# A change to a kernel

A Trainium2 kernel in Tile for eight cores. Each change is traced through the code before it is run; then its result is given, and at the end why.

## The inputs

From the reference program:

~~~python
D_MODEL = 1024
BATCH = 1
SEQ = 512
DEPTH = 1
HEAD_DIM = 64
N_HEADS_SB = 8
N_HEADS_FOX = 8
D_SB = N_HEADS_SB * HEAD_DIM
D_FOX = N_HEADS_FOX * HEAD_DIM
D_MIX = D_SB + D_FOX
D_IN = 3 * D_SB + 3 * D_FOX + N_HEADS_FOX
D_FF = 2816
D_PLE = 256
BLOCK_Q = 128
EPS = 1e-6
FFN_RES_WEIGHT = 0.5
FORGET_BIAS_INIT = 3.0
kernel_name = "hybrid_stickbreak_fox_macaron_block"
_drawn_inputs = setup_float32
def setup_float32(seed: int = 0) -> dict:
    key = jax.random.key(0)
    ks = iter(jax.random.split(key, 32))
    def dense(shape, fan_in):
        return jax.random.normal(next(ks), (DEPTH,) + shape, jnp.float32) * (fan_in ** -0.5)
    def gain(dim):
        return 1.0 + 0.02 * jax.random.normal(next(ks), (DEPTH, dim), jnp.float32)
    inp = {}
    inp["x"] = jax.random.normal(next(ks), (BATCH, SEQ, D_MODEL), jnp.float32)
    inp["p"] = jax.random.normal(next(ks), (DEPTH, BATCH, SEQ, D_PLE), jnp.float32)
    inp["ffn1_pre_g"] = gain(D_MODEL)
    inp["ffn1_w_gate"] = dense((D_MODEL, D_FF), D_MODEL)
    inp["ffn1_w_up"] = dense((D_MODEL, D_FF), D_MODEL)
    inp["ffn1_w_down"] = dense((D_FF, D_MODEL), D_FF)
    inp["ffn1_post_g"] = gain(D_MODEL)
    inp["mix_pre_g"] = gain(D_MODEL)
    inp["w_in"] = dense((D_MODEL, D_IN), D_MODEL)
    inp["b_forget"] = FORGET_BIAS_INIT + 0.5 * jax.random.normal(next(ks), (DEPTH, N_HEADS_FOX), jnp.float32)
    inp["sb_group_g"] = gain(D_SB)
    inp["fox_group_g"] = gain(D_FOX)
    inp["w_out"] = dense((D_MIX, D_MODEL), D_MIX)
    inp["mix_post_g"] = gain(D_MODEL)
    inp["ffn2_pre_g"] = gain(D_MODEL)
    inp["ffn2_w_gate"] = dense((D_MODEL, D_FF), D_MODEL)
    inp["ffn2_w_up"] = dense((D_MODEL, D_FF), D_MODEL)
    inp["ffn2_w_down"] = dense((D_FF, D_MODEL), D_FF)
    inp["ffn2_post_g"] = gain(D_MODEL)
    inp["ple_pre_g"] = gain(D_MODEL)
    inp["w_ple_gate"] = dense((D_MODEL, D_MODEL), D_MODEL)
    inp["w_ple_proj"] = dense((D_PLE, D_MODEL), D_PLE)
    inp["ple_post_g"] = gain(D_MODEL)
    return inp
def setup_float32(seed=0):
    import zlib
    import numpy as np
    out = dict(_drawn_inputs(seed))
    spreads = {}
    factors = {'ffn1_pre_g': 3.938,
     'ffn1_post_g': 5.565,
     'mix_pre_g': 3.333,
     'sb_group_g': 23.919,
     'fox_group_g': 24.442,
     'mix_post_g': 12.32,
     'ffn2_pre_g': 24.019,
     'ffn2_post_g': 37.685,
     'ple_pre_g': 33.9,
     'ple_post_g': 24.111}
    for name, (base, spread) in spreads.items():
        noise = np.random.default_rng([zlib.crc32(name.encode()), seed]).standard_normal(out[name].shape)
        drawn = base * np.exp(spread * noise) if base else spread * noise
        out[name] = __import__('jax').numpy.asarray(drawn.astype(out[name].dtype))
    for name, factor in factors.items():
        out[name] = (out[name] * factor).astype(out[name].dtype)
    return out
def setup_inputs():
    return {k: jnp.asarray(v).astype(jnp.bfloat16) for k, v in setup_float32(0).items()}
~~~

## The kernel

This version passes the check below.

~~~python
import concourse.bass as bass
from concourse import mybir
from concourse.libnrt import PhysicalAddress, get_dma_mask_from_physical, logical_to_physical_core_id
AF = mybir.ActivationFunctionType
ALU = mybir.AluOpType
BF = mybir.dt.bfloat16
F16 = mybir.dt.float16
F32 = mybir.dt.float32
EPS = 1e-6
ACT_SCALE = 2.0 ** -6
NEG = -1.0e30
AGC = {1: ((0, 1), (1, 3), (3, 5), (5, 8)), 2: ((0, 1), (1, 4), (4, 8))}
RSC = ((0, 2), (2, 5), (5, 7), (7, 8))
LN_SET = "natural_log_exp_and_others"
def input_shard_spec():
    a = ("core_a", "core_b", "hbm")
    g = ("core_b", "hbm")
    spec = {
        "x": (None, "core_a", None),
        "p": (None, None, a, None),
        "b_forget": (None, a),
    }
    for n in ("ffn1", "ffn2"):
        spec[n + "_w_gate"] = (None, None, g)
        spec[n + "_w_up"] = (None, None, g)
        spec[n + "_w_down"] = (None, g, None)
    return spec
class Kernel:
    def __init__(self, tc, ins, outs, pool, pp):
        self.tc, self.nc, self.ins, self.out = tc, tc.nc, ins, outs[0]
        self.pool, self.pp = pool, pp
        self.n = 0
    def sb(self, shape, dt, name, tag=None):
        return self.pool.tile(shape, dt, name=name, tag=tag or name)
    def after(self, later, earlier):
        self.tc.add_manual_dep(
            later.ins,
            earlier.ins.name,
            mybir.DependencyInfo(mybir.DependencyClass.Sync, mybir.DependencyReason.DATA),
            reason="load order",
        )
    def mm(self, out, lhsT, rhs, start, stop, share=False):
        return self.nc.tensor.matmul(out, lhsT, rhs, start=start, stop=stop, skip_group_check=share)
    def buffers(self):
        sb = self.sb
        self.B = [self.pp.tile([128, 512], F32, name=f"bank{i}") for i in range(8)]
        self.rs = {}
        self.ag = {}
        for n in (1, 2):
            self.rs[n] = [sb([128, 4, b - a, 64], F16, f"rsin{n}_{a}") for a, b in RSC]
        self.ag[1] = [sb([128, b - a, 8, 64], F16, f"agin1_{a}") for a, b in AGC[1]]
        self.ag[2] = [sb([128, 4, b - a, 64], F16, f"agin2_{a}") for a, b in AGC[2]]
        self.oin = sb([128, 8, 64], F16, "oin")
        self.fin = [sb([128, 7, 256], BF, f"fin{i}") for i in range(2)]
    def shared(self):
        t = self.rs[1] + self.ag[1] + [self.oin] + self.ag[2] + self.rs[2] + self.fin
        return [x[:] for x in t]
    def consts(self):
        nc, sb = self.nc, self.sb
        g = nc.gpsimd
        self.identb = sb([128, 128], BF, "identb")
        self.ident = sb([128, 128], F16, "ident")
        self.onesb = sb([128, 128], BF, "onesb")
        self.blkb = sb([128, 128], BF, "blkb")
        self.eps = sb([128, 1], F32, "eps")
        self.epss = sb([128, 1], F32, "epss")
        self.un = sb([128, 128], F16, "un")
        self.negones = sb([128, 128], F16, "negones")
        self.masksb = sb([128, 128], BF, "masksb")
        self.maskfx = sb([128, 128], BF, "maskfx")
        self.tri = sb([128, 512], F16, "tri")
        self.one32 = sb([1, 1], F32, "one32")
        nc.vector.memset(self.one32[:], 1.0)
        v = nc.vector
        v.memset(self.eps[:], EPS)
        v.memset(self.epss[:], EPS * ACT_SCALE * ACT_SCALE)
        self.wrm = sb([128, 512], BF, "wrm")
        self.twosb = sb([128, 128], BF, "twosb")
        v.memset(self.onesb[:], 1.0)
        v.memset(self.wrm[:], 0.0)
        v.memset(self.ident[:], 1.0)
        v.memset(self.twosb[:], 2.0)
        def sel(t, base, mult, step, op, fill, n=128):
            g.affine_select(out=t, in_=t, pattern=[[step, n]], compare_op=op, fill=fill, base=base, channel_multiplier=mult)
        sel(self.ident[:], 0, 1, -1, ALU.is_equal, 0.0)
        v.tensor_copy(self.identb[:], self.ident[:])
    def consts_late(self):
        nc = self.nc
        g, v = nc.gpsimd, nc.vector
        def sel(t, base, mult, step, op, fill, n=128):
            g.affine_select(out=t, in_=t, pattern=[[step, n]], compare_op=op, fill=fill, base=base, channel_multiplier=mult)
        g.memset(self.un[:], -1.0)
        sel(self.un[:], 0, 1, -1, ALU.is_ge, 0.0)
        g.memset(self.negones[:], -1.0)
        g.memset(self.masksb[:], 0.0)
        sel(self.masksb[:], 0, -1, 1, ALU.is_gt, NEG)
        g.memset(self.maskfx[:], 0.0)
        sel(self.maskfx[:], 0, 1, -1, ALU.is_ge, NEG)
        g.memset(self.tri[:], 1.0)
        sel(self.tri[:], 0, -1, 1, ALU.is_ge, 0.0, 512)
        g.memset(self.blkb[:], 0.0)
        g.memset(self.blkb[0:64, 0:64], 1.0)
        g.memset(self.blkb[64:128, 64:128], 1.0)
    def load_first(self):
        nc, sb, ins = self.nc, self.sb, self.ins
        x = ins["x"]
        self.x = [sb([128, 1024], BF, f"x{i}", f"early{i}") for i in range(2)]
        self.gpre = sb([8, 128], BF, "gpre")
        self.wg, self.wu, self.wd = {}, {}, {}
        for c in (slice(0, 512), slice(512, 1024)):
            nc.sync.dma_start(out=self.x[0][:, c], in_=x[0, 0:128, c])
        nc.sync.dma_start(out=self.x[1][:], in_=x[0, 128:256, :])
        nc.sync.dma_start(out=self.gpre[:], in_=ins["ffn1_pre_g"][0, :].rearrange("(k p) -> k p", p=128))
        self.alloc_ffn(1)
        for j in range(4):
            self.load_gu(1, j)
    def alloc_ffn(self, n):
        self.wg[n] = [self.sb([128, 2, 704], BF, f"wg{n}_{j}", f"wg{j}") for j in range(4)]
        self.wu[n] = [self.sb([128, 2, 704], BF, f"wu{n}_{j}", f"wu{j}") for j in range(4)]
        self.wd[n] = self.sb([128, 6, 1024], BF, f"wd{n}", "wd")
    def load_gu(self, n, j, gate=True, up=True):
        r = slice(j * 256, (j + 1) * 256)
        for name, w, on in (("gate", self.wg, gate), ("up", self.wu, up)):
            if on:
                src = self.ins[f"ffn{n}_w_{name}"][0, r, :].rearrange("(k p) f -> p k f", p=128)
                self.nc.sync.dma_start(out=w[n][j][:], in_=src)
    def load_down(self, n, gate=None):
        nc = self.nc
        w = self.ins[f"ffn{n}_w_down"]
        def tiles(k, m):
            return nc.sync.dma_start(out=self.wd[n][:, k:m, :], in_=w[0, k * 128:m * 128, :].rearrange("(k p) f -> p k f", p=128))
        d = tiles(0, 3)
        if gate is not None:
            self.after(d, gate)
        for h in range(2):
            nc.sync.dma_start(out=self.wd[n][h * 64:h * 64 + 64, 5, :], in_=w[0, 640:704, :])
        tiles(3, 5)
    def load_small(self):
        nc, sb, ins = self.nc, self.sb, self.ins
        names = ["ffn1_post_g", "mix_pre_g", "mix_post_g", "ffn2_pre_g", "ffn2_post_g", "ple_pre_g"]
        self.gv = sb([56, 128], BF, "gv")
        for i, n in enumerate(names):
            nc.gpsimd.dma_start(out=self.gv[i * 8:(i + 1) * 8, :], in_=ins[n][0, :].rearrange("(k p) -> k p", p=128))
        nc.gpsimd.dma_start(out=self.gv[48:56, 0:64], in_=ins["sb_group_g"][0, :].rearrange("(k p) -> k p", p=64))
        nc.gpsimd.dma_start(out=self.gv[48:56, 64:128], in_=ins["fox_group_g"][0, :].rearrange("(k p) -> k p", p=64))
        self.bfg = sb([128, 1], BF, "bfg")
        nc.gpsimd.dma_start(out=self.bfg[:], in_=ins["b_forget"][0:1, 0:1].to_broadcast([128, 1]))
    def load_own(self):
        nc, sb = self.nc, self.sb
        self.xo = sb([64, 1024], BF, "xo")
        self.pid = nc.sync.partition_id()
        nc.sync.dma_start(out=self.xo[:], in_=self.ins["x"][0, bass.ds((self.pid % 4) * 64, 64), :])
    def load_win(self, part, gate=None):
        nc, sb, ins = self.nc, self.sb, self.ins
        w = ins["w_in"]
        if part == 0:
            self.wq = sb([128, 8, 385], BF, "wq")
        for s, b in list(enumerate((0, 3, 1, 4, 2, 5)))[part * 4:part * 4 + 4]:
            d = nc.sync.dma_start(
                out=self.wq[:, :, s * 64:(s + 1) * 64],
                in_=w[0, :, bass.ds(self.pid * 64 + b * 512, 64)].rearrange("(k p) f -> p k f", p=128),
            )
            if gate is not None:
                self.after(d, gate)
                gate = None
        if part == 1:
            nc.sync.dma_start(out=self.wq[:, :, 384:385], in_=w[0, :, bass.ds(self.pid + 3072, 1)].rearrange("(k p) f -> p k f", p=128))
    def load_wout(self, gate):
        nc = self.nc
        self.wo = self.sb([128, 8, 1024], BF, "wo")
        w = self.ins["w_out"]
        for h in range(2):
            for s in range(0, 8, 4):
                r = slice(h * 512 + s * 64, h * 512 + (s + 4) * 64)
                d = nc.sync.dma_start(
                    out=self.wo[h * 64:(h + 1) * 64, s:s + 4, :], in_=w[0, r, :].rearrange("(s p) n -> p s n", p=64)
                )
                if h == 0 and s == 0:
                    self.after(d, gate)
    def load_ple(self):
        nc, sb, ins = self.nc, self.sb, self.ins
        self.wpp = sb([128, 2, 1024], BF, "wpp")
        nc.sync.dma_start(out=self.wpp[:], in_=ins["w_ple_proj"][0].rearrange("(k p) f -> p k f", p=128))
        self.gpo = sb([128, 512], BF, "gpo")
        for h in range(2):
            nc.sync.dma_start(
                out=self.gpo[h * 64:(h + 1) * 64, :],
                in_=ins["ple_post_g"][0:1, h * 512:(h + 1) * 512].to_broadcast([64, 512]),
            )
    def load_pleg(self, ks, gate=None):
        nc, sb, ins = self.nc, self.sb, self.ins
        for k in ks:
            t = sb([128, 1024], BF, f"wpg{k}", f"early{k}")
            self.wpg.append(t)
            d = nc.sync.dma_start(out=t[:], in_=ins["w_ple_gate"][0, k * 128:(k + 1) * 128, :])
            if gate is not None:
                self.after(d, gate)
                gate = None
    def rstd(self, out, ss, scale, eps):
        nc = self.nc
        self.n += 1
        t = self.sb([128, ss.shape[1]], F32, f"ln{self.n}")
        nc.scalar.activation(t[:], ss, AF.Ln, bias=eps[:, 0:1], scale=scale)
        nc.scalar.activation(out, t[:], AF.Exp, scale=-0.5)
        return t
    def warm(self, n, bank, cols=512):
        for _ in range(n):
            self.mm(self.B[bank][:, 0:cols], self.onesb[:], self.wrm[:, 0:cols], True, True)
    def prenorm_x(self):
        self.hT = self.sb([128, 8, 256], F16, "hT")
        self.gp = self.sb([128, 8], F32, "gp")
        self.rb = self.sb([128, 2, 256], F32, "rb")
        self.rb5 = self.sb([128, 256], F32, "rb5")
        self.xst = {}
    def stat_x(self, i):
        nc = self.nc
        a = self.sb([128, 1], F32, f"ssa{i}")
        b = self.sb([128, 1], F32, f"ssb{i}")
        j = self.sb([128, 1024], BF, f"junk{i}", f"junk{i % 2}")
        nc.scalar.activation(j[:, 0:512], self.x[i][:, 0:512], AF.Square, accum_out=a[:])
        nc.vector.tensor_tensor_reduce(
            out=j[:, 512:1024], in0=self.x[i][:, 512:1024], in1=self.x[i][:, 512:1024], scale=1.0 / 1024, scalar=EPS,
            op0=ALU.mult, op1=ALU.add, accum_out=b[:],
        )
        self.xst[i] = (a, b)
    def rstd_x(self, bank):
        nc = self.nc
        t = [self.sb([128, 1], F32, f"lnx{i}") for i in range(2)]
        r = [self.sb([128, 1], F32, f"rx{i}") for i in range(2)]
        dg = self.sb([128, 256], F16, "dgx")
        for i in range(2):
            a, b = self.xst[i]
            nc.scalar.activation(t[i][:], a[:], AF.Ln, bias=b[:, 0:1], scale=1.0 / 1024)
        for i in range(2):
            nc.scalar.activation(r[i][:], t[i][:], AF.Exp, scale=-0.5)
        for i in range(2):
            nc.vector.tensor_scalar_mul(dg[:, i * 128:i * 128 + 128], self.ident[:], r[i][:])
        self.dgx, self.rbank = dg, self.B[bank][:, 0:256]
    def spread_x(self):
        act, c = self.nc.scalar, ACT_SCALE
        self.mm(self.rbank, self.onesb[:], self.dgx[:], True, True)
        act.copy(self.rb[:, 0, :], self.rbank)
        act.mul(self.rb[:, 1, :], self.rbank, c)
        act.copy(self.rb5[0:64, :], self.rbank[0:64, :])
        act.mul(self.rb5[64:128, :], self.rbank[64:128, :], c)
    XB = (6, 7, 5, 4)
    def trans_x(self, i):
        for k in range(8):
            c = k % 2 * 256 + i * 128
            self.mm(self.B[self.XB[k // 2]][:, c:c + 128], self.x[i][:, k * 128:(k + 1) * 128], self.identb[:], True, True)
    def evac_x(self, k):
        nc, st, c = self.nc, self.B[self.XB[k // 2]], k % 2 * 256
        if k // 2 % 2 == 0:
            nc.scalar.activation(self.hT[:, k, :], st[:, c:c + 256], AF.Copy, scale=self.gp[:, k:k + 1])
        else:
            nc.vector.tensor_scalar_mul(self.hT[:, k, :], st[:, c:c + 256], self.gp[:, k:k + 1])
    def gu(self, n, ks, rhs, ms=range(6), parts=(0, 1)):
        w = (self.wg[n], self.wu[n])
        for k in ks:
            for m in ms:
                b, j, kk = self.B[m], k // 2, k % 2
                for i in parts:
                    if m < 5:
                        self.ffn = self.mm(
                            b[:, i * 256:i * 256 + 256], w[i][j][:, kk, m * 128:m * 128 + 128], rhs(k), k == 0 and i == 0, k == 7, share=True
                        )
                    else:
                        self.mm(b[i * 64:i * 64 + 64, 0:256], w[i][j][:, kk, 640:704], rhs(k), k == 0, k == 7, share=True)
    def silu(self, n, m):
        nc, b = self.nc, self.B[m]
        s = self.sb([128, 256], F16, f"silu{n}_{m}", f"silu{m}")
        p = slice(0, 128) if m < 5 else slice(64, 128)
        if n == 1:
            t = self.sb([128, 512], F16, f"gu{m}", f"gu{(0, 1, 2, 0, 1, 3)[m]}")
            if m < 5:
                nc.vector.tensor_mul(t[:], b[:], self.rb[:].rearrange("p h t -> p (h t)"))
                b = t
            else:
                nc.vector.tensor_mul(t[:, 0:256], b[:, 0:256], self.rb5[:])
                b = t
        gate, up = (b[:, 0:256], b[:, 256:512]) if m < 5 else (b[0:64, 0:256], b[64:128, 0:256])
        nc.scalar.activation(s[p, :], gate, AF.Silu)
        def glu():
            a = self.act[n][m]
            if n == 1:
                nc.vector.tensor_mul(a[p, :], up, s[p, :])
            else:
                nc.vector.scalar_tensor_tensor(out=a[p, :], in0=up, scalar=ACT_SCALE, in1=s[p, :], op0=ALU.mult, op1=ALU.mult)
            if m == 5:
                nc.vector.tensor_copy(a[0:64, :], a[64:128, :])
        return glu
    DB = (6, 7, 5, 0, 1, 2, 3, 4)
    def down(self, n, cc, sem0, head, mid, late=None):
        nc, B = self.nc, self.B
        nd, nm = head
        def step(d, ms):
            for m in ms:
                p = slice(0, 128) if m < 5 else slice(64, 128) if d % 2 else slice(0, 64)
                self.mm(
                    B[self.DB[d]][:, 0:256], self.wd[n][p, m, d * 128:(d + 1) * 128], self.act[n][m][p, :], m == (0 if d < nd else 5), m == 4
                )
        def last(ms, b):
            for m in ms:
                p = slice(0, 128) if m < 5 else slice(64, 128)
                self.mm(
                    B[(4, 6)[b]][:, 0:128], self.wd[n][p, m, 896:1024], self.act[n][m][p, b * 128:b * 128 + 128], m == 5, m == 4
                )
        for d in range(nd):
            step(d, range(nm))
        for d in range(7):
            step(d, range(5, 6))
        last((5,), 0)
        sd, c, jobs = None, 0, []
        for d in range(8):
            if d < 7:
                step(d, range(nm if d < nd else 0, 5))
            else:
                last(range(5), 0)
                last((5, 0, 1, 2, 3, 4), 1)
            a, b = RSC[c]
            if d == a:
                sd = self.sb([128, 4, b - a, 64], F16, f"rsout{n}_{c}", f"rsout{c}")
            src, dst = B[self.DB[d]][:, 0:256].rearrange("p (s t) -> p s t", s=4), sd[:, :, d - a, :]
            if d == 7:
                nc.vector.tensor_copy(dst[:, 0:2], B[4][:, 0:128].rearrange("p (s t) -> p s t", s=2))
                self.sent = nc.scalar.copy(dst[:, 2:4], B[6][:, 0:128].rearrange("p (s t) -> p s t", s=2))
            elif d % 2 == 1:
                nc.scalar.copy(dst, src)
            else:
                nc.vector.tensor_copy(dst, src)
            if d == b - 1:
                jobs.append((self.rs[n][c], lambda q, t=sd: t[:, q], cc.sems[sem0 + c]))
                c += 1
                if c == 1:
                    self.exchange(cc, jobs)
                    jobs = []
            if d == 5:
                mid()
            if d == 6 and late is not None:
                late()
        self.exchange(cc, jobs)
    def exchange(self, cc, jobs):
        for arm in self.tc.SwitchCoreId([mybir.EngineType.Pool], n=512):
            rank = arm.logical % 8
            base, me = arm.logical - rank % 4, rank % 4
            phys = [logical_to_physical_core_id(base + q, arm.node_id_4, trn_type="TRN2") for q in range(4)]
            mask = [[get_dma_mask_from_physical(p, q) for q in phys] for p in phys]
            every = [m[0] & m[1] & m[2] & m[3] for m in mask]
            dst = [PhysicalAddress.from_phys(p, node_id=arm.node_id_4) for p in phys]
            for tile, src, sem in jobs:
                t = [
                    ([src(q)], [bass.Dst(tile[:, me], rid=dst[q].rid, pnc=dst[q].pnc, write_sem=sem.sem)]) for q in range(4)
                ]
                if every[me]:
                    cc.remote_dma_fused([bass.RemoteDMATransfer(dma_engine_mask=every[me], pieces=t)])
                else:
                    for q in range(4):
                        cc.remote_dma_fused([bass.RemoteDMATransfer(dma_engine_mask=mask[me][q], pieces=t[q:q + 1])])
            for tile, src, sem in jobs:
                cc.wait_inc(sem, sum(bin(every[q] or mask[q][me]).count("1") for q in range(4)), acquire=[tile[:]])
    def chain_begin(self, tag, sf, st, gpost, gpp, gsq, xy):
        sb = self.sb
        ch = dict(
            tag=tag, sf=sf, st=st, gpost=gpost, gpp=gpp, gsq=gsq, xy=xy,
            u=sb([128, 8, 64], F16, f"u{tag}"),
            sq=sb([128, 8, 64], BF, f"sq{tag}"),
            xu=sb([128, 8, 64], BF, f"xu{tag}"),
        )
        if gpp is not None:
            ch["ug"] = sb([128, 8, 64], F16, f"ug{tag}")
        return ch
    def scaled(self, out, f, g, k0, k1):
        n = k1 - k0
        k = slice(k0, k1)
        self.nc.vector.tensor_mul(out[:, k, :], f.rearrange("p (k t) -> p k t", k=n), g[:, k].unsqueeze(2).to_broadcast([128, n, 64]))
    def scaled_act(self, out, bank, g, k0, k1):
        for k in range(k0, k1):
            o = (k - k0) * 64
            self.nc.scalar.activation(out[:, k, :], bank[:, o:o + 64], AF.Copy, scale=g[:, k:k + 1])
    def chain_chunk(self, ch, f, k0, k1, late=False):
        nc = self.nc
        k = slice(k0, k1)
        fk = f.rearrange("p (k t) -> p k t", k=k1 - k0)
        if not late:
            nc.scalar.activation(ch["sq"][:, k, :], fk, AF.Square)
        if ch["gpp"] is None and 0 < k0 < 5:
            self.scaled(ch["u"], f, ch["gpost"], k0, k1)
        nc.vector.tensor_mul(ch["xu"][:, k, :], fk, ch["xy"][:, k, :])
        if ch["gpp"] is not None:
            self.scaled(ch["ug"], f, ch["gpp"], k0, k1)
        if late:
            return lambda: nc.scalar.activation(ch["sq"][:, k, :], fk, AF.Square)
    def sums_f(self, ch, k0, k1):
        for kk in range(k0, k1):
            self.mm(ch["sf"][:, 0:64], self.onesb[:], ch["sq"][:, kk, :], kk == 0, kk == 7)
    def sums_s(self, ch, k0, k1):
        st = ch["st"]
        for kk in range(k0, k1):
            self.mm(st[:, 64:128], ch["gsq"][:, kk:kk + 1].to_broadcast([128, 128]), ch["sq"][:, kk, :], kk == 0, kk == 7, share=True)
        for kk in range(k0, k1):
            self.mm(st[:, 128:192], self.twosb[:], ch["xu"][:, kk, :], False, kk == 7, share=True)
    def chain_end(self, ch, eps, xg, s0, send, early=None):
        nc, sb, tag, st = self.nc, self.sb, ch["tag"], ch["st"]
        v = nc.vector
        r = sb([128, 64], F16, f"r{tag}")
        rr = sb([128, 64], F32, f"rr{tag}")
        ln = self.rstd(r[:], ch["sf"][:, 0:64], 1.0 / 1024, eps)
        nc.scalar.activation(rr[:], ln[:], AF.Exp, scale=-1.0)
        if early is not None:
            early()
        q = [sb([128, 64], F32, f"q{tag}{i}") for i in range(4)]
        w = sb([128, 8, 64], F16, f"w{tag}")
        def wr(a, b):
            v.tensor_mul(w[:, a:b, :], ch["ug"][:, a:b, :], r[:].unsqueeze(1).to_broadcast([128, b - a, 64]))
        pieces = AGC[int(tag[1] != "1") + 1]
        m = pieces[-1][0]
        def add(a, b):
            v.tensor_add(w[:, a:b, :], w[:, a:b, :], xg[:, a:b, :])
        v.tensor_mul(q[1][:], st[:, 128:192], r[:])
        v.tensor_mul(q[0][:], st[:, 64:128], rr[:])
        v.tensor_add(q[2][:], q[1][:], s0[:])
        wr(0, 1)
        v.tensor_add(q[3][:], q[0][:], q[2][:])
        wr(1, m)
        r1 = sb([128, 64], F16, f"rn{tag}")
        self.rstd(r1[:], q[3][:], 1.0 / 1024, self.eps)
        add(0, m)
        wr(m, 8)
        h = sb([128, 8, 64], F16, f"h{tag}")
        for i, (a, b) in enumerate(pieces):
            if a == m:
                add(m, 8)
            v.tensor_mul(h[:, a:b, :], w[:, a:b, :], r1[:].unsqueeze(1).to_broadcast([128, b - a, 64]))
            send(i, h[:, a:b, :])
        return r, q[3]
    def chain_x(self, ch, r, x):
        nc, sb, tag = self.nc, self.sb, ch["tag"]
        v = nc.vector
        t = sb([128, 8, 64], F16, f"t{tag}")
        xn = sb([128, 8, 64], F32, f"x{tag}")
        v.tensor_mul(t[:], ch["u"][:], r[:].unsqueeze(1).to_broadcast([128, 8, 64]))
        v.tensor_add(xn[:], t[:], x[:])
        return xn
    def times(self, name, x, g, scale=1.0):
        t = self.sb([128, 8, 64], F16, name)
        self.nc.vector.scalar_tensor_tensor(
            out=t[:], in0=x[:], scalar=scale, in1=g.unsqueeze(2).to_broadcast([128, 8, 64]), op0=ALU.mult, op1=ALU.mult
        )
        return t
    def scale_pleg(self, g, ks):
        self.wpgs = [t[:].bitcast(F16) for t in self.wpg]
        for k in ks:
            self.nc.vector.tensor_scalar_mul(self.wpgs[k], self.wpg[k][:], g[:, k:k + 1])
    def gate_mm(self, out, src, ks, c0=0, c1=512):
        for k in ks:
            for h in range(2):
                self.mm(
                    out[h * 64:(h + 1) * 64, 0:c1 - c0], src[:, k, :], self.wpgs[k][:, h * 512 + c0:h * 512 + c1], k == 0, k == 7, share=True
                )
    def back(self, src, dst):
        for k in range(8):
            h = k // 4
            self.mm(dst[h * 64:(h + 1) * 64, (k % 4) * 128:(k % 4 + 1) * 128], src[:, k, :], self.ident[:], True, True)
    def reduce_first(self, n):
        v, t, w = self.nc.vector, self.rs[n][0], RSC[0][1] * 64
        s = self.sb([128, 4, w], F32, f"fsum{n}", "rb")
        p = [t[:, R, :, :].rearrange("p k t -> p (k t)") for R in range(4)]
        v.tensor_add(s[:, 0, :], p[0], p[1])
        v.tensor_add(s[:, 1, :], p[2], p[3])
        v.tensor_add(s[:, 2, :], s[:, 0, :], s[:, 1, :])
        return s[:, 2, :]
    def reduce_rs(self, n, c, bank):
        a, b = RSC[c]
        w = (b - a) * 64
        for R in range(4):
            i = self.mm(self.B[bank][:, 0:w], self.ident[:], self.rs[n][c][:, R, :, :], R == 0, R == 3)
            if R == 0:
                self.reduced = i
        return self.B[bank][:, 0:w]
    def gather(self, cc, i, src, sem):
        k = cc.remote_dma_broadcast_einops(self.ag[1][i][:], src, remote_sem=cc.sems[sem], repeat="R p k t -> S p k R t")
        cc.wait_inc(cc.sems[sem], k, acquire=[self.ag[1][i][:]])
    def hk(self, n, k):
        for i, (a, b) in enumerate(AGC[n]):
            if a <= k < b:
                if n == 2:
                    return self.ag[2][i][:, :, k - a, :]
                return self.ag[n][i][:, k - a, :, :].rearrange("p r t -> p (r t)")
    def qkv(self, scale):
        nc, B, sb = self.nc, self.B, self.sb
        def qk(k):
            h = self.hk(1, k)
            self.mm(B[0][:], self.wq[:, k, 0:128], h, k == 0, k == 7)
            self.mm(B[1][:], self.wq[:, k, 128:256], h, k == 0, k == 7)
        def vf(k):
            h = self.hk(1, k)
            for i in range(4):
                bank, o = B[2 + i // 2], (i % 2) * 129
                first = k == 0 and i % 2 == 0
                self.mm(bank[:, o:o + 129], h[:, i * 128:(i + 1) * 128], self.wq[:, k, 256:385], first, k == 7, share=True)
        for k in range(4):
            qk(k)
            vf(k)
        for k in range(4, 8):
            qk(k)
        for k in range(4, 7):
            vf(k)
        self.q = q = sb([128, 512], F16, "q")
        self.k = k = sb([128, 512], F16, "k")
        self.v = v = sb([128, 4, 128], F16, "v")
        for c in (slice(256, 512), slice(0, 256)):
            nc.vector.tensor_scalar_mul(q[:, c], B[0][:, c], 0.125)
            nc.scalar.copy(k[:, c], B[1][:, c])
        scale()
        self.z = z = [B[4][:, 0:512], B[5][:, 0:384], B[6][:, 0:256], B[6][:, 256:384]]
        self.L = L = [B[1][:, 384:512], B[2][:, 0:256], B[1][:, 0:384], B[0][:, 0:512]]
        def zqk(j):
            self.mm(z[j], k[0:64, j * 128:(j + 1) * 128], q[0:64, j * 128:512], j != 3, False, share=True)
        def lqk(i):
            self.mm(L[i], q[64:128, i * 128:(i + 1) * 128], k[64:128, 0:(i + 1) * 128], i != 0, False, share=True)
        def lmask(i):
            self.mm(L[i][:, i * 128:(i + 1) * 128], self.identb[:], self.maskfx[:], False, True, share=True)
        def zmask(j):
            self.mm(z[j][:, 0:128], self.identb[:], self.masksb[:], False, False, share=True)
        for j, i in ((2, 3), (3, 2)):
            zqk(j)
            lqk(i)
        zmask(3)
        zmask(2)
        vf(7)
        zqk(1)
        lqk(0)
        zqk(0)
        zmask(1)
        zmask(0)
        self.sp = sp = [sb([128, 512 - j * 128], F16, f"sp{j}") for j in range(4)]
        spf = sb([128, 4], F16, "spf")
        fv = [B[2 + i][:, 0:258].rearrange("p (i c) -> p i c", i=2) for i in range(2)]
        nc.scalar.activation(sp[3][:], z[3], AF.Softplus)
        for i in range(2):
            nc.scalar.activation(spf[:, 2 * i:2 * i + 2], fv[i][:, :, 128], AF.Softplus, bias=self.negb[:], scale=-1.0)
        for j in (2, 1, 0):
            nc.scalar.activation(sp[j][:], z[j], AF.Softplus)
        for i in range(2):
            nc.vector.tensor_copy(v[:, 2 * i:2 * i + 2, :], fv[i][:, :, 0:128])
        nc.scalar.preload_act_table_set(LN_SET)
        for i in range(4):
            self.mm(
                B[7][:, i * 128:512], spf[:, i:i + 1].to_broadcast([128, 128]), self.tri[:, 0:512 - i * 128], i == 0, i == 3
            )
        for i in (3, 2, 0):
            lmask(i)
        lqk(1)
        lmask(1)
    def attention(self, gate):
        nc, B, sb = self.nc, self.B, self.sb
        v, z, L, sp = self.v, self.z, self.L, self.sp
        cb = sb([128, 512], F32, "cb")
        nc.vector.tensor_copy(cb[:], B[7][:])
        for j in (3, 2, 1, 0):
            for jj in range(3, j, -1):
                self.mm(z[j][:, (jj - j) * 128:], self.negones[:], sp[jj][:], False, False, share=True)
            self.mm(z[j], self.un[:], sp[j][:], False, True, share=True)
        nl, nm, P, ssum = [None] * 4, [None] * 4, [None] * 4, [None] * 4
        for i in (3, 2, 1, 0):
            w = (i + 1) * 128
            nl[i] = sb([128, w], F32, f"nl{i}")
            nm[i] = sb([128, 1], F32, f"nm{i}")
            nc.vector.tensor_tensor_reduce(
                out=nl[i][:], in0=L[i], in1=cb[:, 0:w], scale=-1.0, scalar=3.0e38, op0=ALU.add, op1=ALU.min, accum_out=nm[i][:]
            )
        dg, rc = {}, {}
        a = [sb([128, 512 - j * 128], F16, f"a{j}") for j in range(4)]
        def aexp(j):
            nc.scalar.activation(a[j][:], z[j], AF.Exp)
        for i in (3, 2, 1, 0):
            w = (i + 1) * 128
            P[i] = sb([128, w], F16, f"P{i}")
            ssum[i] = sb([128, 1], F32, f"ssum{i}")
            nc.scalar.activation(P[i][:], nl[i][:], AF.Exp, bias=nm[i][:], scale=-1.0, accum_out=ssum[i][:])
        for j in (3, 2, 1, 0):
            aexp(j)
        T = [B[0][:, 0:128], *L[1:]]
        osb, ofx = (B[1][0:64, 0:256], B[5][0:64, 0:256]), (B[6][64:128, 0:256], B[7][64:128, 0:256])
        so = sb([128, 8, 64], F16, "so")
        PT = sb([128, 4, 512], F16, "PT")
        def norm(*ii):
            for i in ii:
                rc[i] = sb([128, 1], F32, f"rc{i}")
                nc.vector.reciprocal(rc[i][:], ssum[i][:])
            for i in ii:
                dg[i] = sb([128, 128], F16, f"dg{i}")
                nc.vector.tensor_scalar_mul(dg[i][:], self.ident[:], rc[i][:])
                for j in range(i + 1):
                    self.mm(T[i][:, j * 128:(j + 1) * 128], P[i][:, j * 128:(j + 1) * 128], dg[i][:], True, True)
        def back(i, eng):
            src = T[i].rearrange("p (j c) -> p j c", c=128)
            dst = PT[:, 0:i + 1, i * 128:(i + 1) * 128]
            if eng is nc.scalar:
                nc.scalar.copy(dst, src)
            else:
                nc.vector.tensor_copy(dst, src)
        def pv(i):
            for j in range(i + 1):
                self.mm(ofx[i // 2][:, i % 2 * 128:i % 2 * 128 + 128], v[:, j, 64:128], PT[:, j, i * 128:(i + 1) * 128], j == 0, j == i)
        gate(range(0, 4))
        norm(3)
        gate(range(4, 5))
        norm(2)
        back(3, nc.vector)
        def av(j, n):
            lo = max(j * 128, n * 256)
            self.mm(osb[n][:, lo - n * 256:256], v[:, j, 0:64], a[j][:, lo - j * 128:(n + 1) * 256 - j * 128], j == n * 2 + 1, j == 0, share=True)
        gate(range(5, 6))
        norm(1, 0)
        pv(3)
        back(2, nc.vector)
        for j in (3, 2, 1):
            av(j, 1)
        back(1, nc.scalar)
        back(0, nc.vector)
        pv(2)
        av(0, 1)
        av(1, 0)
        av(0, 0)
        nc.vector.tensor_copy(so[64:128, 4:8].rearrange("p s t -> p (s t)"), ofx[1])
        for n in (1, 0):
            nc.scalar.copy(so[0:64, n * 4:n * 4 + 4].rearrange("p s t -> p (s t)"), osb[n])
        pv(1)
        pv(0)
        self.sent = nc.vector.tensor_copy(so[64:128, 0:4].rearrange("p s t -> p (s t)"), ofx[0])
        return so
    def group_norm(self):
        nc, B, sb = self.nc, self.B, self.sb
        ss = B[7][:, 0:64]
        sq = sb([128, 8, 64], BF, "sqo")
        w = sb([128, 8, 64], F16, "wo_")
        nc.scalar.activation(sq[:, 0:3, :], self.oin[:, 0:3, :], AF.Square)
        nc.vector.tensor_mul(sq[:, 3:8, :], self.oin[:, 3:8, :], self.oin[:, 3:8, :])
        for kk in (0, 1, 2, 3, 4, 5, 6, 7):
            self.mm(ss, self.blkb[:], sq[:, kk, :], kk == 0, kk == 7)
        nc.vector.tensor_mul(w[:], self.oin[:], self.gg.unsqueeze(2).to_broadcast([128, 8, 64]))
        r = sb([128, 64], F16, "ro")
        self.rstd(r[:], ss, 1.0 / 512, self.eps)
        mg = sb([128, 8, 64], F16, "mg")
        for h in range(2):
            k = slice(h * 4, h * 4 + 4)
            nc.vector.tensor_mul(mg[:, k, :], w[:, k, :], r[:].unsqueeze(1).to_broadcast([128, 4, 64]))
        self.mg = mg
    def mix_out(self, c, bank):
        m = self.B[bank][:, 0:128]
        for dd in range(2):
            d = c * 2 + dd
            for s in range(8):
                self.mm(
                    m[:, dd * 64:dd * 64 + 64], self.wo[:, s, d * 128:(d + 1) * 128], self.mg[:, s, :],
                    s == 0 and dd == 0, s == 7, share=True,
                )
        return m
    def run(self, cc):
        nc, B, sb = self.nc, self.B, self.sb
        A, V = nc.scalar, nc.vector
        self.act = {n: [sb([128, 256], F16, f"act{n}_{m}", f"act{m}") for m in range(6)] for n in (1, 2)}
        self.load_first()
        nc.scalar.preload_act_table_set(LN_SET)
        self.consts()
        self.load_small()
        self.prenorm_x()
        self.load_own()
        self.load_down(1)
        self.load_win(0)
        self.wpg = []
        self.warm(3, 0)
        self.warm(1, 0, 256)
        self.trans_x(0)
        self.stat_x(0)
        self.warm(1, 0, 384)
        self.mm(B[1][:, 0:8], self.gpre[:], self.identb[0:8, 0:8], True, True)
        V.tensor_copy(self.gp[:], B[1][:, 0:8])
        self.trans_x(1)
        self.warm(1, 0, 256)
        for k in (0, 2, 1, 3, 4, 6, 5, 7):
            self.evac_x(k)
        self.stat_x(1)
        self.rstd_x(6)
        nc.scalar.preload_act_table(AF.Silu)
        self.consts_late()
        def h1(k):
            return self.hT[:, k, :]
        for ks, ms in (((0, 1), range(4)), ((0, 1), (4,)), ((2, 3), range(5))):
            for part in range(2):
                self.gu(1, ks, h1, ms, (part,))
        self.spread_x()
        self.gu(1, range(4), h1, (5,))
        for part in range(2):
            self.gu(1, (4, 5), h1, range(3), (part,))
        self.gu(1, (6, 7), h1, range(3), (0,))
        gt = sb([128, 56], F32, "gt")
        xT = sb([128, 8, 64], BF, "xT")
        xsq = sb([128, 8, 64], BF, "xsq")
        s0 = sb([128, 64], F32, "s0")
        xp = B[6][:].rearrange("p (k t) -> p k t", k=8)
        glu = None
        for m in (0, 1, 2, 5, 3, 4):
            if m < 3:
                self.gu(1, (6, 7), h1, (m,), (1,))
            else:
                self.gu(1, range(4, 8), h1, (m,))
            last, glu = glu, self.silu(1, m)
            if last is not None:
                last()
            if m == 2:
                self.mm(B[7][:, 0:56], self.gv[:], self.identb[0:56, 0:56], True, True)
                for k in range(8):
                    self.mm(xp[:, k, :], self.xo[:, k * 128:(k + 1) * 128], self.identb[0:64, 0:64], k == 0, k == 7, share=True)
                A.copy(gt[:], B[7][:, 0:56])
                A.copy(xT[:], xp)
        glu()
        A.activation(xsq[:], xT[:], AF.Square)
        self.gg = gt[:, 48:56]
        g1post, gmpre, gmpost, g2pre, g2post, gppre = (gt[:, i * 8:(i + 1) * 8] for i in range(6))
        for t in (g1post, g2post):
            V.tensor_scalar_mul(t, t, 0.5)
        gpp = [sb([128, 8], F32, f"gpp{i}") for i in range(2)]
        for t, a, b in zip(gpp, (g1post, gmpost), (gmpre, g2pre)):
            V.tensor_mul(t[:], a, b)
        gph = sb([128, 8], F32, "gph")
        V.tensor_scalar_mul(gph[:], gppre, 0.5)
        gs = sb([128, 56], BF, "gs")
        V.tensor_mul(gs[:], gt[:], gt[:])
        self.negb = sb([128, 1], F32, "negb")
        V.tensor_scalar_mul(self.negb[:], self.bfg[:], -1.0)
        xy = sb([128, 8, 64], F16, "xy0")
        nc.gpsimd.tensor_mul(xy[:], xT[:], g1post.unsqueeze(2).to_broadcast([128, 8, 64]))
        xg = sb([128, 8, 64], F16, "xg0")
        nc.gpsimd.tensor_mul(xg[:], xT[:], gmpre.unsqueeze(2).to_broadcast([128, 8, 64]))
        nc.scalar.preload_act_table_set(LN_SET)
        redb = (6, 0, 1, 7)
        ch = self.chain_begin("f1", B[2], B[3], g1post, gpp[0], gs[:, 0:8], xy)
        def piece(n, c, ch=ch, redb=redb, late=False):
            f = ch["first"] if c == 0 else self.reduce_rs(n, c, redb[c])
            return self.chain_chunk(ch, f, *RSC[c], late=late)
        def first(n, ch=ch):
            ch["first"] = self.reduce_first(n)
        self.down(1, cc, 0, (4, 3), lambda: first(1))
        piece(1, 0)
        self.load_win(1, self.sent)
        self.load_pleg(range(2))
        for k in range(8):
            self.mm(B[5][:, 0:64], self.onesb[:], xsq[:, k, :], k == 0, k == 7)
        A.copy(s0[:], B[5][:, 0:64])
        piece(1, 1)
        piece(1, 2)
        self.sums_f(ch, 0, 5)
        piece(1, 3)
        self.sums_f(ch, 5, 8)
        self.sums_s(ch, 0, 8)
        self.warm(11, 4)
        r, s0 = self.chain_end(ch, self.epss, xg, s0, lambda i, h: self.gather(cc, i, h, 4 + i))
        for c in range(4):
            f = ch["first"] if c == 0 else B[redb[c]][:, 0:(RSC[c][1] - RSC[c][0]) * 64]
            self.scaled(ch["u"], f, g1post, *RSC[c])
        gate = nc.scalar.preload_act_table(AF.Softplus)
        x1 = self.chain_x(ch, r, xT)
        x16 = sb([128, 8, 64], F16, "x16")
        nc.scalar.copy(x16[:], x1[:])
        xg = self.times("xg1", x1, g2pre)
        xy = self.times("xy1", x1, gmpost)
        self.load_pleg(range(2, 8), gate)
        self.scale_pleg(gph, range(2))
        self.qkv(lambda: self.scale_pleg(gph, range(2, 6)))
        self.alloc_ffn(2)
        self.load_wout(gate)
        self.load_gu(2, 0)
        so = self.attention(lambda ks: self.gate_mm(B[3], x16, ks))
        self.scale_pleg(gph, range(6, 8))
        self.warm(4, 0)
        self.gate_mm(B[3], x16, range(6, 8))
        k = cc.remote_dma_broadcast_einops(self.oin[:], so[:], remote_sem=cc.sems[8], rearrange="R p S t -> S p R t")
        cc.wait_inc(cc.sems[8], k, acquire=[self.oin[:]])
        self.prow = sb([64, 256], BF, "prow")
        self.after(nc.sync.dma_start(out=self.prow[:], in_=self.ins["p"][0, 0, :, :]), self.sent)
        for j in range(1, 4):
            self.load_gu(2, j)
        pas = sb([128, 512], F32, "pas", "junk1")
        x2T = sb([128, 512], F32, "x2T", "junk0")
        self.group_norm()
        A.copy(pas[:], B[3][:])
        self.back(x16, B[1])
        A.copy(x2T[:], B[1][:])
        ch = self.chain_begin("m2", B[0], B[1], gmpost, gpp[1], gs[:, 16:24], xy)
        mb = (4, 5, 2, 3)
        for c in range(4):
            m = self.mix_out(c, mb[c])
            self.chain_chunk(ch, m, c * 2, c * 2 + 2)
            if c > 1:
                self.scaled_act(ch["u"], B[mb[c - 2]], gmpost, c * 2 - 4, c * 2 - 2)
        self.sums_f(ch, 0, 8)
        self.sums_s(ch, 0, 8)
        jobs = []
        r, s2 = self.chain_end(
            ch, self.eps, xg, s0, lambda i, h: jobs.append((self.ag[2][i], lambda q, h=h: h, cc.sems[9 + i])),
            lambda: [self.scaled_act(ch["u"], B[mb[c]], gmpost, c * 2, c * 2 + 2) for c in (2, 3)],
        )
        self.exchange(cc, jobs)
        pT = sb([128, 2, 64], BF, "pT")
        for j in range(2):
            self.mm(B[7][:, j * 64:j * 64 + 64], self.prow[:, j * 128:(j + 1) * 128], self.identb[0:64, 0:64], True, True)
        A.mul(pT[:], B[7][:, 0:128].rearrange("p (j t) -> p j t", j=2), 0.5)
        self.gate_mm(B[6], ch["u"], range(6))
        for h in range(2):
            self.mm(B[2][h * 64:(h + 1) * 64, 0:1], r[0:1, :], self.ident[0:1, 0:1], True, True, share=True)
            self.mm(B[2][h * 64:(h + 1) * 64, 1:2], s2[0:1, :], self.one32[0:1, 0:1], False, True, share=True)
        rs2 = sb([128, 2], F32, "rs2T")
        self.back(ch["u"], B[7])
        self.gate_mm(B[6], ch["u"], range(6, 8))
        A.copy(rs2[:], B[2][:, 0:2])
        nc.scalar.preload_act_table(AF.Silu)
        x2 = self.chain_x(ch, r, x1)
        xy = self.times("xy2", x2, g2post)
        V.scalar_tensor_tensor(out=pas[:], in0=B[6][:], scalar=rs2[:, 0:1], in1=pas[:], op0=ALU.mult, op1=ALU.add)
        V.scalar_tensor_tensor(out=x2T[:], in0=B[7][:], scalar=rs2[:, 0:1], in1=x2T[:], op0=ALU.mult, op1=ALU.add)
        s2T = sb([128, 1], F32, "s2T")
        V.tensor_scalar(out=s2T[:], in0=rs2[:, 1:2], scalar1=1.0 / 1024, scalar2=EPS, op0=ALU.mult, op1=ALU.add)
        def h2(k):
            return self.hk(2, k)
        self.gu(2, (0, 1), h2, range(5))
        self.load_down(2, self.ffn)
        self.load_ple()
        self.gu(2, (2, 3), h2, range(5))
        self.gu(2, range(8), h2, (5,))
        self.silu(2, 5)()
        for m in range(5):
            self.gu(2, (4, 5, 6, 7), h2, (m,))
            self.silu(2, m)()
        nc.scalar.preload_act_table_set("exp_and_others")
        ch = self.chain_begin("f3", None, None, g2post, None, None, xy)
        redb2 = (6, 0, 4, 2)
        st2 = sb([128, 8, 2], BF, "st2")
        V.memset(st2[:], 1.0 / 1024)
        V.tensor_scalar_mul(st2[:, :, 1], gs[:, 32:40], 1.0 / 1024)
        two = sb([128, 1], BF, "two")
        V.memset(two[:], 2.0 / 1024)
        mhalf = sb([128, 1], F32, "mhalf")
        V.memset(mhalf[:], -0.5)
        self.down(2, cc, 12, (2, 4), lambda: first(2, ch), lambda: self.scaled(ch["u"], ch["first"], g2post, *RSC[0]))
        piece(2, 0, ch, redb2)
        pb, ut, st, s1p, ppg = (B[3], B[5]), B[0], B[1], B[7], B[6]
        H = [slice(h * 256, h * 256 + 256) for h in range(2)]
        def gates(a, b, hs=(0, 1)):
            for h in hs:
                self.gate_mm(pb[h], ch["u"], range(a, b), H[h].start, H[h].stop)
        def rpow(out, ms):
            nc.gpsimd.tensor_tensor(out=out, in0=ms, in1=mhalf[:], op=ALU.pow)
        def sums(a, b):
            for k in range(a, b):
                for h in range(2):
                    o = st[h * 64:(h + 1) * 64]
                    self.mm(o[:, 0:2], ch["sq"][:, k, :], st2[:, k, :], k == 0, k == 7, share=True)
            for k in range(a, b):
                for h in range(2):
                    o = s1p[h * 64:(h + 1) * 64]
                    self.mm(o[:, 0:1], ch["xu"][:, k, :], two[:], k == 0, k == 7, share=True)
        piece(2, 1, ch, redb2)
        gates(0, 2)
        sq = piece(2, 2, ch, redb2, late=True)
        piece(2, 3, ch, redb2)
        sq()
        for c in (2, 3):
            self.scaled_act(ch["u"], B[redb2[c]], g2post, *RSC[c])
        sums(0, 5)
        gates(2, 3)
        sums(5, 8)
        gates(3, 8, (0,))
        gates(3, 8, (1,))
        self.back(ch["u"], ut)
        for j in range(2):
            for h in range(2):
                self.mm(
                    ppg[h * 64:(h + 1) * 64, :], pT[:, j, :], self.wpp[:, j, h * 512:(h + 1) * 512], j == 0, j == 1, share=True
                )
        sm = sb([128, 1], F32, "smp")
        sc = sb([128, 2], F32, "scp")
        V.tensor_scalar_add(sm[:], st[:, 0:1], EPS * ACT_SCALE * ACT_SCALE)
        V.tensor_copy(sc[:, 0:1], st[:, 1:2])
        V.tensor_copy(sc[:, 1:2], s1p[:, 0:1])
        r = sb([128, 1], F32, "rf3")
        rpow(r[:], sm[:])
        q = [sb([128, 1], F32, f"qp{i}") for i in range(2)]
        V.scalar_tensor_tensor(out=q[0][:], in0=sc[:, 0:1], scalar=r[:], in1=sc[:, 1:2], op0=ALU.mult, op1=ALU.add)
        V.scalar_tensor_tensor(out=q[1][:], in0=q[0][:], scalar=r[:], in1=s2T[:], op0=ALU.mult, op1=ALU.add)
        r3 = sb([128, 1], F32, "r3p")
        rpow(r3[:], q[1][:])
        ty = sb([128, 2, 512], F32, "ty", "hT")
        xe = sb([128, 2, 512], F32, "xe")
        t, y, x3, e = ty[:, 0, :], ty[:, 1, :], xe[:, 0, :], xe[:, 1, :]
        for h, c in enumerate(H):
            V.scalar_tensor_tensor(out=t[:, c], in0=pb[h][:, 0:256], scalar=r[:], in1=pas[:, c], op0=ALU.mult, op1=ALU.add)
            nc.scalar.activation(y[:, c], t[:, c], AF.Tanh, scale=r3[:])
        ej = sb([128, 512], F32, "ej", "junk1")
        e2 = sb([128, 512], BF, "e2")
        es = sb([128, 2], F32, "es2")
        def x3_half(c):
            V.scalar_tensor_tensor(out=x3[:, c], in0=ut[:, c], scalar=r[:], in1=x2T[:, c], op0=ALU.mult, op1=ALU.add)
        x3_half(H[0])
        for h, c in enumerate(H):
            V.scalar_tensor_tensor(out=e[:, c], in0=y[:, c], scalar=1.0, in1=ppg[:, c], op0=ALU.add, op1=ALU.mult)
        nc.scalar.activation(e2[:, H[0]], e[:, H[0]], AF.Square, scale=1.0 / 32, accum_out=es[:, 0:1])
        nc.gpsimd.tensor_mul(ej[:, H[0]], e[:, H[0]], self.gpo[:, H[0]])
        V.tensor_tensor_reduce(
            out=e2[:, H[1]], in0=e[:, H[1]], in1=e[:, H[1]], scale=1.0 / 1024, scalar=es[:, 0:1], op0=ALU.mult, op1=ALU.add, accum_out=es[:, 1:2]
        )
        em = sb([128, 1], F32, "em")
        cross = [(slice(h * 64, h * 64 + 64), slice(64 - h * 64, 128 - h * 64)) for h in range(2)]
        for a, b in cross:
            V.scalar_tensor_tensor(out=em[a, :], in0=es[b, 1:2], scalar=EPS, in1=es[a, 1:2], op0=ALU.add, op1=ALU.add)
        re = sb([128, 1], F32, "re")
        rpow(re[:], em[:])
        x3_half(H[1])
        V.tensor_mul(ej[:, H[1]], e[:, H[1]], self.gpo[:, H[1]])
        fo = sb([128, 512], BF, "fo")
        for c in H:
            V.scalar_tensor_tensor(out=fo[:, c], in0=ej[:, c], scalar=re[:], in1=x3[:, c], op0=ALU.mult, op1=ALU.add)
        self.collect(cc, fo, H)
    def collect(self, cc, fo, H):
        nc, tc = self.nc, self.tc
        T = mybir.EngineType
        pieces = [(t, c, h) for t, c in zip(self.fin, H) for h in range(2)]
        for arm in tc.SwitchCoreId([T.Pool, T.SP, T.Activation], n=512):
            rank = arm.logical % 8
            base = arm.logical - rank
            phys = [logical_to_physical_core_id(base + q, arm.node_id_4, trn_type="TRN2") for q in range(8)]
            lanes = [get_dma_mask_from_physical(p, phys[0]) for p in phys]
            dst = PhysicalAddress.from_phys(phys[0], node_id=arm.node_id_4)
            for (t, c, h), sem in zip(pieces, cc.sems[16:20]):
                p = slice(h * 64, h * 64 + 64)
                if rank:
                    cc.remote_dma(t[p, rank - 1, :], fo[p, c], remote_sem=sem, pid=dst.pnc, routing_id=dst.rid, dma_engine_mask=lanes[rank])
            if rank == 0:
                for eng, h in ((nc.sync, 0), (nc.scalar, 1)):
                    eng.dma_start(out=self.out[0, 0:64, h * 512:h * 512 + 512], in_=fo[h * 64:h * 64 + 64, :])
                for i, ((t, c, h), sem) in enumerate(zip(pieces, cc.sems[16:20])):
                    p = slice(h * 64, h * 64 + 64)
                    cc.wait_inc(sem, sum(bin(m).count("1") for m in lanes[1:]), acquire=[t[p]])
                    (nc.sync, nc.scalar)[i % 2].dma_start(
                        out=self.out[0, 64:512, h * 512 + c.start:h * 512 + c.stop].rearrange("(r t) c -> t r c", t=64), in_=t[p]
                    )
def kernel(tc, ins, outs):
    with tc.sbuf_pool(name="sb", bufs=1) as pool, tc.psum_pool(name="ps", bufs=1) as pp:
        k = Kernel(tc, ins, outs, pool, pp)
        k.buffers()
        with tc.manual_schedule():
            with tc.collective(replica_groups=[list(range(8))], shared_outs=k.shared(), sems=20) as cc:
                k.run(cc)
~~~

## The check

Each version is built for the chip and then run in the instruction-level simulator with its race detector on. The run must end, and the outputs must be finite and agree with the reference within bounds. A version can fail by a data race, a semaphore race, a deadlock, NaN or inf, wrong values, a read of memory that it has not written, or a refusal by the build. The simulator fills memory that was never written with NaN and refuses most reads of bytes that still belong to an earlier tile. Tile gives a tile its slot at its first write; tiles of one tag take their slots in the order in which the code first writes them, while other ready work may be reordered; a deadlock over slots is found when the kernel is built. The race detector takes semaphore waits and drains, with what follows from them, as order. Queue order serves between TensorE's matmuls and transposes, except in the row-tile case below; on another engine it does not order a compute instruction's write after an earlier compute instruction's read, whatever the distance. It also counts as data races, when nothing orders them, two engines on one PSUM bank and 32-partition quadrant, reads included; two matmuls from different row tiles of one tiling mode into one bank and quadrant; and two Pool instructions in which different Q7 cores both read or both write the same 16 partitions, the cores being counted from each operand's start partition. A wait on an engine's compute instruction covers its earlier compute instructions. Most reads of SBUF or PSUM bytes last written under another tensor's name are refused, padding included.

## Change 1, to the kernel above

~~~diff
--- before.py
+++ after.py
@@ -98,6 +98,7 @@
         sel(self.maskfx[:], 0, 1, -1, ALU.is_ge, NEG)
         g.memset(self.tri[:], 1.0)
         sel(self.tri[:], 0, -1, 1, ALU.is_ge, 0.0, 512)
+        g.memset(self.act5[:], 0.0)
         g.memset(self.blkb[:], 0.0)
         g.memset(self.blkb[0:64, 0:64], 1.0)
         g.memset(self.blkb[64:128, 64:128], 1.0)
@@ -288,6 +289,7 @@
                 nc.vector.scalar_tensor_tensor(out=a[p, :], in0=up, scalar=ACT_SCALE, in1=s[p, :], op0=ALU.mult, op1=ALU.mult)
             if m == 5:
                 nc.vector.tensor_copy(a[0:64, :], a[64:128, :])
+                nc.gpsimd.tensor_copy(self.act5[64:128, :], a[64:128, 128:256])
         return glu
     DB = (6, 7, 5, 0, 1, 2, 3, 4)
     def down(self, n, cc, sem0, head, mid, late=None):
@@ -301,10 +303,9 @@
                 )
         def last(ms, b):
             for m in ms:
-                p = slice(0, 128) if m < 5 else slice(64, 128)
-                self.mm(
-                    B[(4, 6)[b]][:, 0:128], self.wd[n][p, m, 896:1024], self.act[n][m][p, b * 128:b * 128 + 128], m == 5, m == 4
-                )
+                p = slice(64, 128) if m == 5 and b == 0 else slice(0, 128)
+                x = self.act5[:] if m == 5 and b == 1 else self.act[n][m][p, b * 128:b * 128 + 128]
+                self.mm(B[(4, 6)[b]][:, 0:128], self.wd[n][p, m, 896:1024], x, m == 5, m == 4)
         for d in range(nd):
             step(d, range(nm))
         for d in range(7):
@@ -661,6 +662,7 @@
         nc, B, sb = self.nc, self.B, self.sb
         A, V = nc.scalar, nc.vector
         self.act = {n: [sb([128, 256], F16, f"act{n}_{m}", f"act{m}") for m in range(6)] for n in (1, 2)}
+        self.act5 = sb([128, 128], F16, "act5")
         self.load_first()
         nc.scalar.preload_act_table_set(LN_SET)
         self.consts()
~~~

### Trace

1. The diff, hunk by hunk.
 - `consts_late`: adds `g.memset(self.act5[:], 0.0)` on Pool, 128 partitions by 128 fp16.
 - `silu`/`glu`, m == 5: adds `nc.gpsimd.tensor_copy(self.act5[64:128, :], a[64:128, 128:256])` after the Vector copy of `a`.
 - `last` in `down`: for m == 5 and b == 1, the moving operand becomes `self.act5[:]` and the stationary one all 128 rows of `wd[:, 5, 896:1024]`, into bank 6.
 - `run`: adds `self.act5 = sb([128, 128], F16, "act5")` just after the `self.act` list.

2. Values of the new matmul. `load_down` writes `w[0, 640:704, :]` into rows 0:64 and again into rows 64:128 of `wd[n][:, 5, :]`, so both halves are finite and written. With rows 0:64 of `act5` zero and rows 64:128 holding tokens 128:256, the 128-row product is 0 plus the old 64-row product. N is 128, and the operands are fp16 and bf16 as in the neighbouring matmuls. The b == 0 call keeps rows 64:128, and m < 5 keeps `slice(0, 128)`. The arithmetic is unchanged.

3. Operands of the Pool copy. Source and destination are SBUF, both start at partition 64, both are 64 by 128 fp16. PSUM is not touched, so the Trainium skill's PSUM page, which bars GpSimd from PSUM, raises no objection.

4. Do the Pool memset and the Pool copy race? The memset starts at partition 0, so cores 4 to 7 write rows 64:128; the copy starts at partition 64, so under the check cores 0 to 3 write those rows. A wait between them is needed. The Trainium skill's GPSIMD page says program order does not hold Q7 cores against each other and asks for a semaphore wait. Tile records the write-after-write on `act5` and generates semaphores; the existing `blkb[:]` memset followed by `blkb[64:128, 64:128]` has the same shape of dependency. The wait itself is not printed, so this remains a minor doubt.

5. Which slot does `act5` occupy? `sb` is `self.pool.tile(shape, dt, name=name, tag=tag or name)`. The new call passes no tag, so its tag is "act5". The line directly above it is `sb([128, 256], F16, f"act{n}_{m}", f"act{m}")`: for m = 5 the names are `act1_5` and `act2_5`, and the tag is f"act{5}", which is also "act5". The pool is opened with `bufs=1`. Three tiles therefore share one slot of 512 bytes per partition: `act1_5`, `act2_5` and the new `act5`.

6. First writes under tag "act5", in code order. First: `g.memset(self.act5[:], 0.0)` in `consts_late`, called before any `gu`. Second: `nc.vector.tensor_mul(a[p, :], up, s[p, :])` in the n = 1, m = 5 `glu`, run when the loop `(0, 1, 2, 5, 3, 4)` reaches m = 3 and calls `last()`. Third: the n = 2, m = 5 `glu`.

7. Could the slot pass from `act5` to `act1_5` in time? A release depends on all accessors of the tile. The accessors of `act5` are the memset, the Pool copy in the n = 1 `glu`, the bank 6 matmul in `down(1)`, the Pool copy in the n = 2 `glu`, and the matmul in `down(2)`. The first write of `act1_5` must wait for that release. Yet the n = 1 Pool copy reads `a[64:128, 128:256]` with `a = self.act[1][5]`, so it must follow the first write of `act1_5`.

8. The cycle: write of `act1_5` waits for release of `act5`; release of `act5` waits for the Pool copy; the Pool copy waits for the write of `act1_5`. With one buffer there is no second slot. Could reordering put `act1_5` first? The first writes of one tag stay in code order, so the memset keeps its place. Even in the opposite order, the Pool copy would need both tiles live at once.

9. The second FFN adds the same conflict: `act2_5` waits for `act5`, whose last reader in `down(2)` needs `act2_5` through the copy. The first FFN meets it earlier.

10. Weighing. The numerics hold, and the Pool write pair is only a possible concern that would need a running program. The shared tag is certain on every schedule and is met during slot allocation. The forecast is a deadlock over the "act5" slot, found while the kernel is built.

Verdict before the run: it deadlocks (chance of passing: 3 in 100).

### Result

The version deadlocked.

~~~text
concourse.bass_interp.DeadlockException: Deadlock detected!
Tile act1_5_136 (needed by I-422, InstTensorTensor from kernel.py::287) is waiting for a slot of tag 'act5' of pool 'sb' (bufs=1); all of that tag's slots are held by act5_143.
If the tiles on a line above must be live at the same time, raise bufs= for their tag or give some of them another tag.
Core 0, ins I-423, InstTensorCopy from kernel.py::291 deadlocked waiting for instruction I-422, InstTensorTensor from kernel.py::287 to complete in instruction I-423
Core 0, ins I-424, InstTensorCopy from kernel.py::292 deadlocked waiting for instruction I-422, InstTensorTensor from kernel.py::287 to complete in instruction I-424
Core 0, ins I-435, InstTensorTensor from kernel.py::277 deadlocked waiting for instruction I-423, InstTensorCopy from kernel.py::291 to start in instruction I-435
Core 0, ins I-436, InstActivation from kernel.py::283 deadlocked waiting for instruction I-435, InstTensorTensor from kernel.py::277 to complete in instruction I-436
Core 0, ins I-437, InstTensorTensor from kernel.py::287 deadlocked waiting for instruction I-435, InstTensorTensor from kernel.py::277 to start in instruction I-437
Core 0, ins I-438, InstTensorTensor from kernel.py::287 deadlocked waiting for instruction I-435, InstTensorTensor from kernel.py::277 to complete in instruction I-438
Core 0, ins I-438, InstTensorTensor from kernel.py::287 deadlocked waiting for instruction I-436, InstActivation from kernel.py::283 to complete in instruction I-438
Core 0, ins I-438, InstTensorTensor from kernel.py::287 deadlocked waiting for instruction I-437, InstTensorTensor from kernel.py::287 to start in instruction I-438
Core 0, ins I-439, InstActivation from kernel.py::721 deadlocked waiting for instruction I-436, InstActivation from kernel.py::283 to start in instruction I-439
Core 0, ins I-440, InstTensorScalarPtr from kernel.py::725 deadl
~~~

## Trying a fix

Steps 5 to 8 found it: `act5_143` holds the one slot of tag 'act5' (bufs=1), `act1_5_136` waits for it at I-422, and I-424, the Pool copy at line 292, waits for I-422. The cut message adds followers. The new tile needs its own tag.

~~~diff
--- before.py
+++ after.py
@@ -663,5 +663,5 @@
         A, V = nc.scalar, nc.vector
         self.act = {n: [sb([128, 256], F16, f"act{n}_{m}", f"act{m}") for m in range(6)] for n in (1, 2)}
-        self.act5 = sb([128, 128], F16, "act5")
+        self.act5 = sb([128, 128], F16, "act5pad")
         self.load_first()
         nc.scalar.preload_act_table_set(LN_SET)
~~~

The tag `act5pad` occurs nowhere else, so `act1_5` can be written while the padded tile is live, and `act2_5` then waits only for `act1_5`. The cost is 256 bytes per partition, which should fit. The hidden risk is Pool: the copy starts at partition 64, while the memset before and the `xy` product after start at 0. The passing `blkb` memsets have the same write pattern, but no Pool read from partition 64 passed before. Chance of passing: 80 in 100.

The patched version passed the check.

The pass confirms that a tag of its own frees the slot, that the extra 256 bytes per partition fit, and that the Pool accesses from partition 64 raise no race in the check. It does not show what orders them, and the patched version was not run on a chip. The patch cures the fault for the check, gives up no part of the change and adds no wait.

## Why change 1 failed

Tiles of one tag share its `bufs` slots; the check adds that a tile gets its slot at its first write and that first writes of one tag keep code order. Before the change that tag served only the m = 5 tiles of the two FFNs, and the first of them has its last use in `down(1)`, before the second is written. Neither is written from the other, so one slot sufficed.

On a chip. The build stops while the instructions are being ordered, so no program exists and nothing reaches a chip.

The trace in hindsight. Step 5 decided it, by expanding `f"act{m}"` for m = 5 and comparing it with the new tile's default tag; steps 7 and 8 closed the cycle. The doubt left open in step 4, the Pool memset from partition 0 against the Pool copy from partition 64, is settled for the check: the patched version keeps both instructions and passed. The same pass supports the values in step 2. The conflict in step 9 follows from the same tag, but no run reached it.

To carry over. When a change adds a tile through a helper whose tag defaults to the name, expand every formatted tag in that pool and compare; on a match, check whether more tiles than `bufs` must be live at once; under `bufs=1` that is so when a use of the tile written first depends on the first write of the other, as when one is copied into the other.
